# Transformer layer: gated linear attention, latent attention, merge and gated feed-forward

A Trainium2 kernel in Tile, and a series of changes to it. Each change is traced through the code, then its result is given.

The kernel runs one layer over 1024 tokens of width 1024: a normalisation, a gated linear attention branch, a latent attention branch with rotary keys, a gated merge of the two, and a gated feed-forward block. Most products are three matmuls on operands split into a high and a low part by ScalarE and VectorE, and several large projections use a seven-product block scheme with operand sums (`wino`, `gla_out` and the last loop). Python generators interleave the phases: each `run` or `back` issues one or more steps of a side phase between the products of the main one. Operands live in SBUF slots of shared tags (`u`, `h`, `wh`, `wl`, `raw`), partial sums in the PSUM tags `A` and `B`, and intermediate blocks in DRAM tiles such as `maD` and `omD`. Semaphores are generated from the order in which the code reads and writes each tile, and a slot returns to its tag when the last access of its tile is done.

## The inputs

The reference program's inputs, by name, type and shape:

~~~text
x: float32 [1, 1024, 1024]
positions: int32 [1, 1024]
pre_mix_norm: float32 [1, 1024]
w_in: float32 [1, 1024, 3792]
w_a2: float32 [1, 16, 512]
b_a2: float32 [1, 512]
gla_norm: float32 [1, 256]
w_o_gla: float32 [1, 1024, 1024]
q_norm: float32 [1, 384]
w_uq: float32 [1, 384, 1536]
kv_norm: float32 [1, 256]
w_ukv: float32 [1, 256, 2048]
w_o_mla: float32 [1, 1024, 1024]
w_gate: float32 [1, 1024, 2048]
b_gate: float32 [1, 2048]
w_out: float32 [1, 1024, 1024]
post_mix_norm: float32 [1, 1024]
pre_ffn_norm: float32 [1, 1024]
w_ffn_gate: float32 [1, 1024, 2816]
w_ffn_up: float32 [1, 1024, 2816]
w_ffn_down: float32 [1, 2816, 1024]
post_ffn_norm: float32 [1, 1024]
~~~

## The kernel

This version passes the check below. Parts that the changes do not touch are left out, as marked.

~~~python
import math
from contextlib import ExitStack
import concourse.bass as bass
import concourse.tile as tile
from concourse import mybir
F32 = mybir.dt.float32
F32R = mybir.dt.float32r
I32 = mybir.dt.int32
AF = mybir.ActivationFunctionType
ALU = mybir.AluOpType
AX = mybir.AxisListType
PSUM = bass.MemoryType.PSUM
DRAM = bass.MemoryType.DRAM
P = 128
D = 1024
KD = D // P
S = 1024
NT = S // P
H2 = 512
HEADS_A = 4
DV = 256
HEADS_B = 8
CQ = 3
CKV = 2
NOPE = 128
ROPE = 64
DFF = 2816
KF = DFF // P
KH = KF // 2
EPS = 1e-6
MASKED = -3.0e38
INV_FREQ_BITS = [
# ... lines 33 to 37 left out
G_PRE, G_PM, G_PF, G_PO, G_Q, G_KV, G_GLA, G_BG, G_INV, G_ONE = 0, 8, 16, 24, 32, 35, 37, 39, 55, 56
G_N = 57
C_ID, C_ONES, C_REV, C_CH = 0, 128, 256, 384
C_N = 414
NU = 34
NH = 15
NRAW = 12
NW = 7
NPRE = 16
HPRE = 14
def body(tc, a, out):
# ... lines 49 to 51 left out
    cp = ctx.enter_context(tc.tile_pool(name="cp", bufs=1))
    sp = ctx.enter_context(tc.tile_pool(name="sp", bufs=1))
    pp = ctx.enter_context(tc.tile_pool(name="pp", bufs=1, space=PSUM))
    dp = ctx.enter_context(tc.tile_pool(name="dp", bufs=1, space=DRAM))
    cnt = [0]
    def nm(s):
        cnt[0] += 1
        return f"{s}_{cnt[0]}"
    def U(shape, dt=F32, name="u"):
        return sp.tile(shape, dt, tag="u", name=nm(name), bufs=NU)
    def Hf(name="h", dt=F32, shape=(P, H2)):
        return sp.tile(list(shape), dt, tag="h", name=nm(name), bufs=NH)
    def A(shape=(P, 2, H2), name="pA"):
        return pp.tile(list(shape), F32, tag="A", name=nm(name), bufs=2)
    def B(shape=(P, H2), name="pB"):
        return pp.tile(list(shape), F32, tag="B", name=nm(name), bufs=4)
    def tiny(n, name="ty"):
        return sp.tile([P, n], F32, tag="tiny", name=nm(name), bufs=16)
    def mm(o, l, r, start, stop, skip=False):
        pe.matmul(o, l, r, start=start, stop=stop, skip_group_check=skip)
    def mm3(o, l, r, first, last, skip=False):
        mm(o, l[0], r[0], first, False, skip)
        mm(o, l[0], r[1], False, False, skip)
        mm(o, l[1], r[0], False, last, skip)
    def split(src, h, l):
        act.copy(h, src)
        dve.tensor_tensor(l, src, h.bitcast(F32), op=ALU.subtract)
    def wraw(src):
        n = src.shape[-1]
        raw = sp.tile([P, H2], F32, tag="raw", name=nm("raw"), bufs=NRAW)[:, :n]
        dma(raw, src)
        return raw
    def wop(src):
        n = src.shape[-1]
        h = sp.tile([P, H2], F32R, tag="wh", name=nm("wh"), bufs=NW)[:, :n]
        l = sp.tile([P, H2], F32R, tag="wl", name=nm("wl"), bufs=NW)[:, :n]
        split(src, h, l)
        return h, l
    def wload(src, n=P):
        res = []
        w = src.shape[-1]
        for c in range(0, w, H2):
            e = min(w, c + H2)
            h, l = wop(wraw(src[:, c:e]))
            for k in range((e - c) // n):
                res.append((h[:, k * n:(k + 1) * n], l[:, k * n:(k + 1) * n]))
        return res
    def cols(t, sl):
        return t[0][:, sl], t[1][:, sl]
    def proj(o, w, acts, sl):
        for kt, t in enumerate(acts):
            mm3(o, w[kt], cols(t, sl), kt == 0, kt == len(acts) - 1)
    HS = [slice(0, 512), slice(512, 1024)]
    ALL = slice(0, H2)
    def run(gen, n=1):
        if gen is not None:
            for _ in range(n):
                if next(gen, None) is None:
                    return
    def finish(gen):
        for _ in gen:
            pass
    bg = []
    def back(n=1):
        while bg and n > 0:
            if next(bg[0], None) is None:
                bg.pop(0)
            else:
                n -= 1
    cst = cp.tile([P, C_N], F32, name="cst")
    gn = cp.tile([P, G_N], F32, name="gn")
# ... lines 123 to 125 left out
    mhalf = cp.tile([P, 1], F32, name="mhalf")
    pool.memset(mhalf, -0.5)
    def g(c):
        return gn[:, c:c + 1]
    def rpow(dst, src, n):
        pool.tensor_tensor(dst, src, mhalf.broadcast_to([P, n]), op=ALU.pow)
# ... lines 132 to 149 left out
    csD = dp.tile([2, 32, 1024], F32, name="csD")
    cnD = dp.tile([5, P, 1024], F32, name="cnD")
    kpD = dp.tile([2, P, 1024], F32, name="kpD")
    crD = dp.tile([5, 2, P, H2], F32, name="crD")
    krD = dp.tile([64, 1024], F32, name="krD")
    oD = dp.tile([8, P, 1024], F32, name="oD")
    gD = dp.tile([7, 4, P, H2], F32, name="gD")
    soD = dp.tile([4, 4, P, H2], F32, name="soD")
    gaD = dp.tile([8, P, 1024], F32, name="gaD")
    maD = dp.tile([8, P, 1024], F32, name="maD")
    mgD = dp.tile([2, 8, P, H2], F32, name="mgD")
    gbD = dp.tile([8, P, 1024], F32, name="gbD")
    omD = dp.tile([8, P, 1024], F32, name="omD")
    x1D = dp.tile([2, 8, P, H2], F32, name="x1D")
    p1D = dp.tile([2, 16, P, H2], F32, name="p1D")
    hnD = dp.tile([8, P, 1024], F32, name="hnD")
    fD = dp.tile([8, KH, P, H2], F32, name="fD")
    sD = dp.tile([4, 4, P, KH * P], F32, name="sD")
    def rotary():
        R = lambda: Hf("rr", F32, (P, 256))
        pos = Hf("pos", I32, (P, 256))
        dma(pos, a["pos"])
        MAGIC = 1.5 * 2 ** 23
        TWO_PI = 2 * math.pi
# ... lines 174 to 176 left out
        def rnd(src, scale):
            t, o = R(), R()
            dve.tensor_scalar(t, src, scale, MAGIC, op0=ALU.mult, op1=ALU.add)
            dve.tensor_scalar(o, t, MAGIC, None, op0=ALU.subtract)
            return o
        def fma(n, c, add):
            o = R()
            dve.scalar_tensor_tensor(o, n, c, add, op0=ALU.mult, op1=ALU.add)
            return o
        def turns(m, step):
            c = (step / TWO_PI) % 1.0
            c = c - round(c)
            ch = round(c * 2 ** 12) / 2 ** 12
            f = R()
            dve.tensor_scalar(f, m, ch, None, op0=ALU.mult)
            r = rnd(f, 1.0)
            o = R()
            dve.tensor_tensor(o, f, r, op=ALU.subtract)
            return fma(m, c - ch, o)
        def wrap(v):
            n = rnd(v, 1.0 / TWO_PI)
            v = fma(n, -PI1, v)
            v = fma(n, -PI2, v)
            return fma(n, -PI3, v)
# ... lines 201 to 227 left out
        for q in range(4):
            dma(csD[0, :, q * 256:(q + 1) * 256], cosT[32 * q:32 * q + 32])
            dma(csD[1, :, q * 256:(q + 1) * 256], sinT[32 * q:32 * q + 32])
    bg.append(rotary())
    kps = [A(name="p_k"), A(name="p_k")] + [B(name="p_k") for _ in range(4)]
    kout = [kps[0][:, 0], kps[0][:, 1], kps[1][:, 0], kps[1][:, 1]] + kps[2:]
    xs, xg = [], []
    sq = U([P, 1024], name="sq")
    for kt in range(KD):
# ... lines 237 to 243 left out
        if kt == 0:
            dma(x[:, HS[1]], a["xT"][kt][:, HS[1]])
        for i, sl in enumerate(pieces):
            act.activation(h[:, sl], x[:, sl], AF.Copy, scale=g(G_PRE + kt))
            dve.scalar_tensor_tensor(l[:, sl], x[:, sl], g(G_PRE + kt), h[:, sl].bitcast(F32), op0=ALU.mult, op1=ALU.subtract)
# ... lines 249 to 254 left out
        else:
            s2 = U([P, 1024], name="s2")
            act.activation(s2, x, AF.Square)
            dve.tensor_tensor(sq, sq, s2, op=ALU.add)
        xs.append(x)
        xg.append((h, l))
        if kt == 0:
            dma(cst, a["cst"])
        else:
            back()
    rtok = cp.tile([P, NT], F32, name="rtok")
# ... lines 266 to 274 left out
    for kt in range(KD):
        for j in range(2):
            mm3(hps[:, j], wha[kt], cols(xg[kt], HS[j]), kt == 0, kt == KD - 1)
        if kt == 0:
            run(nrm[0])
            run(nrm[1])
        elif kt in (1, 3):
            run(nrm[0])
            run(nrm[1])
    back(10)
    hn = []
    for kt in range(KD):
        t = xs[kt]
        for j in range(2):
            dve.scalar_tensor_tensor(t[:, HS[j]], t[:, HS[j]], g(G_PRE + kt), rb[j], op0=ALU.mult, op1=ALU.mult)
        hn.append([])
        for j in range(2):
            hl = U([P, 2, H2], F32R, "hn")
            split(t[:, HS[j]], hl[:, 0], hl[:, 1])
            hn[kt].append((hl[:, 0], hl[:, 1]))
        dma(hnD[kt], t)
        if kt == 1:
# ... lines 297 to 311 left out
    rev = cp.tile([P, P + 30], F32R, name="rev")
    act.copy(rev, cst[:, C_REV:C_REV + P + 30])
    dec = cp.tile([P, HEADS_A, 2 * NT], F32, name="dec")
    def decays():
# ... lines 316 to 318 left out
        for t in range(NT + 1):
            if t < NT:
# ... lines 321 to 330 left out
                split(la, lh, ll)
            if prev is not None:
                u, (ph, pl) = t - 1, prev
                rv = B(name="p_rv")
# ... lines 335 to 352 left out
    def op4(srcs, name):
        res = []
        for s in srcs:
            hl = U([P, 2, H2], F32R, name)
            split(s, hl[:, 0], hl[:, 1])
            res.append((hl[:, 0], hl[:, 1]))
        return res
    def bprod(o, w, bop, first=True):
        h, l = w
        for k in range(4):
            ksl = slice(k * P, (k + 1) * P)
            mm3(o, (h[:, ksl], l[:, ksl]), bop[k], first and k == 0, k == 3, not first)
    def wino(ops, slot, groups, npre, par=0):
        kept = {}
        def prep(gi):
            wn, m0, m1, use = groups[gi]
            r = [[wraw(a[wn][m][:, i * H2:(i + 1) * H2]) for i in range(2)] for m in (m0, m1)]
            sa, sb = U([P, 2, H2], name="sa"), U([P, 2, H2], name="sb")
            d = dict(a11=r[0][0], a12=r[0][1], a22=r[1][1], s1=sa[:, 0], s2=sa[:, 1], s3=sb[:, 0], s4=sb[:, 1])
            if gi < npre:
                kept[gi] = Hf("p1")
                dma(kept[gi], p1D[slot, gi])
            if hasattr(use, "load"):
                for i in (1, 3, 2) if gi < npre else (0, 1, 3, 2):
                    use.load(i)
            dve.tensor_tensor(d["s1"], r[1][0], r[1][1], op=ALU.add)
            dve.tensor_tensor(d["s2"], d["s1"], r[0][0], op=ALU.subtract)
            dve.tensor_tensor(d["s3"], r[0][0], r[1][0], op=ALU.subtract)
            dve.tensor_tensor(d["s4"], r[0][1], d["s2"], op=ALU.subtract)
            return d
        pend = []
        def flush(depth):
            while len(pend) > depth:
                w, f = pend.pop(0)
                f(w)
        def task0(src, f):
            pend.append((wop(src), f))
            flush(2)
        def early1(gi):
            wn, m0, m1, use = groups[gi]
            r = [wraw(a[wn][m0][:, i * H2:(i + 1) * H2]) for i in range(2)]
            st = {}
            if hasattr(use, "load"):
                use.load(0)
            def f1(w):
                st["x"] = B(name="p_pre")
                bprod(st["x"], w, ops["b11"])
                p1 = Hf("p1")
                act.copy(p1, st["x"])
                dma(p1D[slot, gi], p1)
            def f2(w):
                bprod(st["x"], w, ops["b21"], False)
                use(0, st["x"])
            task0(r[0], f1)
            yield 1
            task0(r[1], f2)
            yield 1
        def full(gi, d, nxt, side):
            use = groups[gi][3]
            st = {}
            def banks():
                if (gi + par) % 2:
                    st["y"], st["z"], st["w"], st["x"] = [B(name="p_wb") for _ in range(4)]
                else:
                    q1, q2 = A(name="p_wa"), A(name="p_wa")
                    st["y"], st["z"], st["w"], st["x"] = q1[:, 0], q1[:, 1], q2[:, 0], q2[:, 1]
            def f1(w):
                banks()
                bprod(st["x"], w, ops["b11"])
                st["p1"] = Hf("p1")
                act.copy(st["p1"], st["x"])
            def f6(w):
                if gi < npre:
                    banks()
                    st["p1"] = kept.pop(gi)
                st["u2"], st["u3"] = Hf("u2"), Hf("u3")
                bprod(st["y"], w, ops["t2"])
                dve.tensor_tensor(st["u2"], st["y"], st["p1"], op=ALU.add)
            def f2(w):
                bprod(st["x"], w, ops["b21"], False)
                use(0, st["x"])
            def f7(w):
                bprod(st["y"], w, ops["t3"], False)
                dve.tensor_tensor(st["u3"], st["y"], st["p1"], op=ALU.add)
                if gi < npre:
                    c22()
            def f5(w):
                bprod(st["z"], w, ops["t1"])
                if gi >= npre:
                    c22()
            def c22():
                c = Hf("c22")
                dve.tensor_tensor(c, st["z"], st["u3"], op=ALU.add)
                use(3, c)
            def f4(w):
                bprod(st["w"], w, ops["t4"])
                dve.tensor_tensor(st["u3"], st["w"], st["u3"], op=ALU.add)
                use(2, st["u3"])
            def f3(w):
                bprod(st["z"], w, ops["b22"], False)
                dve.tensor_tensor(st["u2"], st["z"], st["u2"], op=ALU.add)
                use(1, st["u2"])
            res = None
            def task(src, f):
                task0(src, f)
                side(gi)
            if gi >= npre:
                task(d["a11"], f1)
            task(d["s2"], f6)
            if gi >= npre:
                task(d["a12"], f2)
            for n, f in ((("s3", f7), ("s1", f5)) if gi >= npre else (("s1", f5), ("s3", f7))):
                task(d[n], f)
            if nxt is not None:
                res = prep(nxt)
            task(d["a22"], f4)
            task(d["s4"], f3)
            return res
        def early():
            for gi in range(npre):
                yield from early1(gi)
            flush(0)
        def rest(side=lambda gi: None):
            d = prep(0)
            for gi in range(len(groups)):
                d = full(gi, d, gi + 1 if gi + 1 < len(groups) else None, side)
            flush(0)
        return early(), rest, lambda: flush(0)
    def t_ops(ops, b11, b12, b21, b22):
        t3 = Hf("t3")
        dve.tensor_tensor(t3, b22, b12, op=ALU.subtract)
        if len(ops["b22"]) < 4:
            ops["b22"] += op4([b22], "b22")
        yield 1
        dve.tensor_tensor(b12, b12, b11, op=ALU.subtract)
        dve.tensor_tensor(b22, b22, b12, op=ALU.subtract)
        ops["t2"] += op4([b22], "t2")
        ops["t3"] += op4([t3], "t3")
        ops["t1"] += op4([b12], "t1")
        dve.tensor_tensor(b21, b21, b22, op=ALU.subtract)
        ops["t4"] += op4([b21], "t4")
        yield 1
    def spilled_ops(ops, src):
        for p in range(4):
            blk = []
            for q, j in ((p, 0), (p, 1), (p + 4, 0), (p + 4, 1)):
                t = Hf("hb")
                dma(t, src[q][:, HS[j]])
                blk.append(t)
            yield 1
            yield from t_ops(ops, *blk)
    def load4(src):
        t = Hf("ld")
        dma(t, src)
        return op4([t], "ld")[0]
    def down_sums():
        for p in range(4):
            for c in range(0, KH * P, H2):
# ... lines 511 to 516 left out
                dve.tensor_tensor(a12, a12, a11, op=ALU.subtract)
                for i, t in enumerate((a22, a11, a21, a12)):
                    dma(sD[i, p][:, c:e], t)
                yield 1
    def out_sums():
        for p in range(4):
# ... lines 523 to 527 left out
            dve.tensor_tensor(a12, a12, a11, op=ALU.subtract)
            for i, t in enumerate((a22, a11, a21, a12)):
                dma(soD[i, p], t)
            yield 1
    def latent_norm(i):
        m0, n, gcol = ((0, CQ, G_Q), (CQ, CKV, G_KV))[i]
        for j in range(2):
            ts = []
            for m in range(m0, m0 + n):
                t = Hf("cl")
                dma(t, crD[m, j])
                ts.append(t)
            yield 1
            for k, t in enumerate(ts):
                act.activation(t, t, AF.Square)
                if k:
# ... lines 544 to 548 left out
            for m in range(m0, m0 + n):
                t = Hf("cl")
                dma(t, crD[m, j])
                ts.append(t)
            yield 1
            for k, t in enumerate(ts):
                dve.scalar_tensor_tensor(t, t, g(gcol + k), box[0], op0=ALU.mult, op1=ALU.mult)
                dma(cnD[m0 + k][:, HS[j]], t)
# ... lines 557 to 564 left out
    for j in range(2):
        t = Hf("cr")
        act.copy(t, pss[1][:, j])
        dma(crD[2, j], t)
    run(dgen)
    def rot_tables():
        c = U([P, 1024], name="cos")
        s = U([P, 1024], name="sin")
        for q in range(4):
            dma(c[32 * q:32 * q + 32], csD[0])
            dma(s[32 * q:32 * q + 32], csD[1])
        act.mul(s[0:64], s[0:64], -1.0)
        return c, s
    def rotary_key():
        for j in range(2):
            cs = Hf("kc"), Hf("ks")
            for i in range(2):
                for q in range(2):
                    dma(cs[i][32 * q:32 * q + 32], csD[i][:, HS[j]])
            ct, st = cs
            kr = Hf("kr")[0:64]
            dma(kr, krD[:, HS[j]])
# ... lines 587 to 591 left out
            dve.tensor_tensor(tmp[0:64], kx[0:64], st[0:64], op=ALU.mult)
            dve.tensor_tensor(kr, kr, ct[0:64], op=ALU.mult)
            yield 1
            dve.tensor_tensor(kr, kr, tmp[0:64], op=ALU.add)
            kph, kpl = Hf("kph", F32R), Hf("kpl", F32R)
            split(kr, kph[0:64], kpl[0:64])
            for i, t in enumerate((kph, kpl)):
                for q in range(4):
                    src = slice(32 * (q // 2), 32 * (q // 2) + 32)
                    dma(kpD[i, 32 * q:32 * q + 32, HS[j]], t[src].bitcast(F32))
            yield 1
    bg.append(rotary_key())
    kdm = [[U([P, NT, P], F32R, "kdm") for _ in range(2)] for _ in range(2)]
    qm = [[U([P, NT, P], F32R, "qm") for _ in range(2)] for _ in range(2)]
# ... lines 606 to 610 left out
    QS = P ** -0.5
    def gla_scan(hd, vh):
# ... lines 613 to 663 left out
        for t in range(NT):
            nxt = kvp(t + 1) if t + 1 < NT else None
            r = out(t, *cur)
            yield 1
            if r is not None:
                if todo is not None:
                    tr(*todo)
                todo = (t, r)
            cur = nxt
        yield 1
        tr(*todo)
    def v_proj(hd, vh):
        wv = wload(a["wv"][hd], DV)
        for t4 in range(2):
            ps = A((P, 4, DV), "p_v")
            for tt in range(4):
                for kt in range(KD):
                    mm3(ps[:, tt], cols(hn[kt][t4], slice(tt * P, (tt + 1) * P)), wv[kt], kt == 0, kt == KD - 1)
                if tt == 3:
                    vh.append((U([P, 4, DV], F32R, "vh"), U([P, 4, DV], F32R, "vl")))
                    split(ps, *vh[t4])
                yield 1
    def q_evict(ps):
        pv = ps.rearrange("p a (t e c) -> p (a t) e c", t=4, e=2)
        for e in range(2):
            csl = slice(64 * e, 64 * e + 64)
            act.activation(qm[e][0][:, :, csl], pv[:, :, e], AF.Copy, scale=QS)
            dve.scalar_tensor_tensor(qm[e][1][:, :, csl], pv[:, :, e], QS, qm[e][0][:, :, csl].bitcast(F32), op0=ALU.mult, op1=ALU.subtract)
    hops = dict(b11=[t[0] for t in hn[:4]], b21=[t[0] for t in hn[4:]], b22=[t[1] for t in hn[4:]],
                t1=[], t2=[], t3=[], t4=[])
    def lat_use(m0, m1):
        def use(i, src):
            t = Hf("cr")
            act.copy(t, src)
            dma(crD[(m0, m1)[i // 2], i % 2], t)
        return use
    def gate_use(m0, m1):
        def use(i, src):
            m = (m0, m1)[i // 2]
            t = Hf("gate")
            act.activation(t, src, AF.Sigmoid, bias=g(G_BG + m))
            dma((gaD[m] if m < 8 else gbD[m - 8])[:, HS[i % 2]], t)
        return use
    def og_use(m0, m1):
        o, f = {}, {}
        def load(i):
            o[i] = Hf("o")
            dma(o[i], oD[(m0, m1)[i // 2]][:, HS[i % 2]])
            if i == 1:
                f[0] = Hf("f11")
                dma(f[0], gD[0, m0])
        def use(i, src):
            t = Hf("sg")
            act.activation(t, src, AF.Silu)
            t2 = o.pop(i)
            dve.tensor_tensor(t, t, t2, op=ALU.mult)
            if i != 1:
                dma(gD[(0, 1, 1, 6)[i], m0], t)
            if i:
                f[i] = t
            if i == 1:
                b11, b12, b21, b22 = [f.pop(k) for k in range(4)]
                ta, tb = U([P, 2, H2], name="ta"), U([P, 2, H2], name="tb")
                dve.tensor_tensor(ta[:, 1], b12, b11, op=ALU.subtract)
                dve.tensor_tensor(tb[:, 0], b22, ta[:, 1], op=ALU.subtract)
                dve.tensor_tensor(ta[:, 0], b22, b12, op=ALU.subtract)
                dve.tensor_tensor(tb[:, 1], b21, tb[:, 0], op=ALU.subtract)
                for k, x in ((2, tb[:, 0]), (3, ta[:, 0]), (4, ta[:, 1]), (5, tb[:, 1])):
                    dma(gD[k, m0], x)
# ... lines 733 to 736 left out
    hgroups += [("wg", m, m + 4, og_use(m, m + 4)) for m in range(4)]
    hpre, hrest, hflush = wino(hops, 0, hgroups, HPRE)
    q_evict(pss[0])
    vs = [[] for _ in range(HEADS_A)]
    for _ in v_proj(0, vs[0]):
        run(dgen)
    for _ in range(4):
        run(hpre)
        run(dgen)
    finish(dgen)
    hflush()
    ggen = spilled_ops(hops, hnD)
    def all_sums():
        yield from down_sums()
        yield from out_sums()
    sums = all_sums()
    for hd in range(HEADS_A):
        if hd:
            w = wload(a["wq"][hd])
            ps = A(name="p_q")
            for j in range(2):
                proj(ps[:, j], w, [t[j] for t in hn], ALL)
                finish(sgen)
                back()
            q_evict(ps)
# ... lines 762 to 764 left out
                tsl = slice(2 * t2, 2 * t2 + 2)
                split(kF[t2][rsl, :, hd * P:(hd + 1) * P], kdm[e][0][rsl, tsl], kdm[e][1][rsl, tsl])
        fill = v_proj(hd + 1, vs[hd + 1]) if hd + 1 < HEADS_A else hpre
        sgen = gla_scan(hd, vs[hd])
        for i in range(NT + 2):
            run(sgen)
            run(fill)
            if 1 <= i < 9:
                run(sums)
            if hd == HEADS_A - 1 and i >= 5:
                run(ggen)
        if hd + 1 < HEADS_A:
            finish(fill)
            back(2)
    back(100)
    for _ in hpre:
        finish(sgen)
        run(ggen)
    finish(ggen)
    lgen = [x for i in range(2) for x in [latent_norm(i)]]
    def side(gi):
        if gi >= 2 and gi % 2 == 0:
            while lgen and next(lgen[0], None) is None:
                lgen.pop(0)
    hrest(side)
    for x in lgen:
        finish(x)
    osets = []
    def out_set(n, res):
        for p in range(4):
            res.append(load4(gD[n, p]))
            yield 1
    oload = out_set(0, osets)
    def gla_out():
        def weights(n, p):
            if n in (0, 1, 5):
                return a["wog"][2 * p + (n == 5)][:, HS[n > 0]]
            return soD[{2: 1, 3: 2, 4: 0, 6: 3}[n], p]
        def use(p, i, src):
            m, j = 2 * p + i // 2, i % 2
            ga = Hf("ga")
            dma(ga, gaD[m][:, HS[j]])
            dve.tensor_tensor(ga, src, ga, op=ALU.mult)
            dma(maD[m][:, HS[j]], ga)
        def halves():
            t = [U([P, 2, H2], name="po") for _ in range(2)]
            return [t[p // 2][:, p % 2] for p in range(4)]
        finish(oload)
        nxt, osets[:] = list(osets), []
        x = [A(name="p_wog") for _ in range(2)]
        x = [x[p // 2][:, p % 2] for p in range(4)]
        for n in range(7):
            ops, nxt = nxt, []
            loader = out_set(n + 1, nxt) if n < 6 else iter(())
            if n == 0:
                p1 = halves()
            elif n == 2:
                y, u2 = [B(name="p_wog") for _ in range(4)], halves()
            bank = x if n in (0, 1, 4, 6) else y
            for p in range(4):
                w = wload(weights(n, p))
                for k in range(4):
                    mm3(bank[p], w[k], ops[k], n in (0, 2, 4, 5) and k == 0, k == 3, n in (1, 3, 6))
                run(loader)
                yield 1
                if n == 0:
                    act.copy(p1[p], x[p])
                elif n == 1:
                    use(p, 0, x[p])
                elif n == 2:
                    dve.tensor_tensor(u2[p], y[p], p1[p], op=ALU.add)
                elif n == 3:
                    dve.tensor_tensor(p1[p], y[p], p1[p], op=ALU.add)
                elif n == 4:
                    t = Hf("c22")
                    dve.tensor_tensor(t, x[p], p1[p], op=ALU.add)
                    use(p, 3, t)
                elif n == 5:
                    dve.tensor_tensor(p1[p], y[p], p1[p], op=ALU.add)
                    use(p, 2, p1[p])
                else:
                    dve.tensor_tensor(u2[p], x[p], u2[p], op=ALU.add)
                    use(p, 1, u2[p])
            finish(loader)
    cn = []
    for i in range(5):
        t = U([P, 1024], name="cnf")
        dma(t, cnD[i])
        h, l = U([P, 1024], F32R, "cnh"), U([P, 1024], F32R, "cnl")
        split(t, h, l)
        cn.append((h, l))
    kp = []
    for i in range(2):
        t = U([P, 1024], F32R, "kp")
        dma(t.bitcast(F32), kpD[i])
        kp.append(t)
    ct, st = rot_tables()
    SC = (NOPE + ROPE) ** -0.5
    qs, vv, qn, kn = {}, {}, {}, {}
    def pair_prep(pr):
        w = wload(a["wqp"][pr])
        q2 = [U([P, 1024], F32R, "qs") for _ in range(2)]
        for j in range(2):
            ps = B(name="p_qp")
            proj(ps, w, cn[:CQ], HS[j])
            tt, r = Hf("qt"), Hf("qr")
            dve.tensor_tensor(tt[0:64], ps[64:128], st[0:64, HS[j]], op=ALU.mult)
            dve.tensor_tensor(tt[64:128], ps[0:64], st[64:128, HS[j]], op=ALU.mult)
            dve.tensor_tensor(r, ps, ct[:, HS[j]], op=ALU.mult)
            dve.tensor_tensor(r, r, tt, op=ALU.add)
            ql = Hf("ql", F32R)
            act.copy(q2[0][:, HS[j]], r)
            dve.tensor_copy(q2[1][:, HS[j]], r)
            dve.tensor_tensor(ql, r, q2[0][:, HS[j]].bitcast(F32), op=ALU.subtract)
            for b in (0, 64):
                dma(q2[0][b + 32:b + 64, HS[j]].bitcast(F32), ql[b:b + 32].bitcast(F32))
                dma(q2[1][b:b + 32, HS[j]].bitcast(F32), ql[b + 32:b + 64].bitcast(F32))
            yield 1
        for hh in range(2):
            qs[2 * pr + hh] = q2[hh]
        yield from head_prep(2 * pr)
        w = wload(a["wv2"][pr], DV)
        v = [(U([P, 4, DV], F32R, "v2h"), U([P, 4, DV], F32R, "v2l")) for _ in range(2)]
        vv[pr] = v
        for t2 in range(4):
            ps = B((P, 2, DV), "p_v2")
            for i in range(2):
                t = 2 * t2 + i
                for kt in range(CKV):
                    mm3(ps[:, i], cols(cn[CQ + kt], slice(t * P, (t + 1) * P)), w[kt], kt == 0, kt == CKV - 1)
            isl = slice(2 * (t2 % 2), 2 * (t2 % 2) + 2)
            split(ps, v[t2 // 2][0][:, isl], v[t2 // 2][1][:, isl])
            yield 1
    def head_prep(hd):
        for name, d, c in (("wqn", qn, cn[:CQ]), ("wkn", kn, cn[CQ:])):
            w = wload(a[name][hd])
            t = (U([P, 1024], F32R, "qnh"), U([P, 1024], F32R, "qnl"))
            d[hd] = t
            for j in range(2):
                ps = B(name="p_" + name)
                proj(ps, w, c, HS[j])
                split(ps, t[0][:, HS[j]], t[1][:, HS[j]])
                yield 1
    def qk(hd, blk):
        prs = []
        for i in (2 * blk, 2 * blk + 1):
# ... lines 911 to 916 left out
            for b in range(nb):
                o = ps[:, b, 0:cw]
                ksl = slice(b * cw, (b + 1) * cw)
                mm(o, qs[hd][:, qsl], kp[0][:, ksl], True, False)
                mm(o, qs[hd][:, qsl], kp[1][:, ksl], False, False)
                mm3(o, cols(qn[hd], qsl), cols(kn[hd], ksl), False, True)
            last = n - (nb - 1) * cw
# ... lines 924 to 932 left out
            dve.tensor_scalar(pf[:, 0:n], pf[:, 0:n], ri, None, op0=ALU.mult)
            prs.append(pf)
        return prs
    def pt(blk, prs):
        res = []
        for jp in range(blk + 1):
            tp = B((P, 2, 256), "p_pt")
            for jj in range(2):
                j = 2 * jp + jj
                for i in range(2):
                    if j <= 2 * blk + i:
                        pe.transpose(tp[:, jj, i * P:(i + 1) * P], prs[i][:, j * P:(j + 1) * P], ident)
            if jp == blk:
                dve.memset(tp[:, 1, 0:P], 0.0)
            th, tl = Hf("th", F32R, (P, 2, 256)), Hf("tl", F32R, (P, 2, 256))
            split(tp, th, tl)
            res.append((th, tl))
        return res
    def av(hd, blk, ptt):
        po = B((P, 256), "p_av")
        for j in range(2 * blk + 2):
            th, tl = ptt[j // 2]
            vsl = slice((hd % 2) * P, (hd % 2) * P + P)
            v2 = vv[hd // 2][j // 4]
            mm3(po, (v2[0][:, j % 4, vsl], v2[1][:, j % 4, vsl]), (th[:, j % 2], tl[:, j % 2]), j == 0, j == 2 * blk + 1)
        bsl = slice(blk * 256, blk * 256 + 256)
        omf = Hf("omf", F32, (P, 256))
        act.copy(omf, po)
        dma(omD[hd][:, bsl], omf)
    finish(pair_prep(0))
    def prep_all():
        yield from head_prep(1)
        for pr in range(1, HEADS_B // 2):
            yield from pair_prep(pr)
            yield from head_prep(2 * pr + 1)
    mops = dict(b11=[], b21=[], b22=[], t1=[], t2=[], t3=[], t4=[])
    def half0_ops():
        for n, k0 in (("b11", 0), ("b21", 4)):
            for kt in range(k0, k0 + 4):
                mops[n].append(load4(omD[kt][:, HS[0]]))
                if kt % 2:
                    yield 1
    h0gen = half0_ops()
    mgen = spilled_ops(mops, omD)
    need = {}
    n = 0
# ... lines 979 to 985 left out
    pend = None
    for s, (hd, blk) in enumerate(steps):
        if blk == 0 and hd:
            run(gen, need[hd] - done)
            done = max(done, need[hd])
        cur = (hd, blk, qk(hd, blk))
        if pend is not None:
            ptt = pt(pend[1], pend[2])
        tgt = min(total, (s + 2) * total // (len(steps) - 3))
        lim = need.get(hd + 1, total)
        k = max(0, min(tgt, lim) - done)
        run(gen, k)
        done += k
        if pend is not None:
            av(pend[0], pend[1], ptt)
        pend = cur
        if hd == HEADS_B - 1:
            run(oload)
    def merge_use(m0, m1):
        def use(i, src):
            m, j = (m0, m1)[i // 2], i % 2
            gb = Hf("gb")
            dma(gb, gbD[m][:, HS[j]])
            ma = Hf("ma")
            dma(ma, maD[m][:, HS[j]])
            dve.tensor_tensor(gb, src, gb, op=ALU.mult)
            dve.tensor_tensor(gb, gb, ma, op=ALU.add)
            dma(mgD[j, m], gb)
        return use
    for i, _ in enumerate(gla_out()):
        if i == 1:
            ptt = pt(pend[1], pend[2])
        elif i == 2:
            av(pend[0], pend[1], ptt)
        elif i >= 6 and i % 2 == 0:
            run(h0gen)
            run(mgen)
        elif i >= 6:
            run(mgen)
    finish(h0gen)
    finish(mgen)
    _, rest, _ = wino(mops, 0, [("wom", m, m + 1, merge_use(m, m + 1)) for m in range(0, 8, 2)], 0, 1)
    rest()
    def half_out(j, wname, acts, sl, nk, filler=None, mid=None, ahead=False):
        raw = [U([P, 2, H2], name="raw") for _ in range(4)]
        sq = Hf("sq")
        bank = {}
        def part(m, k0):
            if k0 == 0:
                bank[m] = B(name="p_" + wname)
            w = wload(a[wname][m][:, k0 * P:(k0 + 4) * P])
            for kt in range(k0, k0 + 4):
                mm3(bank[m], w[kt - k0], cols(acts[kt], sl), kt == 0, kt == nk - 1)
            if mid is not None:
                run(mid)
        for m in range(8):
            for i in range(3) if m == 0 and ahead else (m,) if m > 2 or not ahead else ():
                part(i, 0)
            part(m, 4)
            ps = bank.pop(m)
            dst = raw[m // 2][:, m % 2]
            act.copy(dst, ps)
            if m == 0:
                act.activation(sq, ps, AF.Square)
            else:
                t = Hf()
                act.activation(t, ps, AF.Square)
                dve.tensor_tensor(sq, sq, t, op=ALU.add)
            if filler is not None:
                filler(m)
        return [raw[m // 2][:, m % 2] for m in range(8)], [sq]
    def load_x(j):
        t = [U([P, 2, H2], name="xr") for _ in range(4)]
        for m in range(8):
            dma(t[m // 2][:, m % 2], a["xT"][m][:, HS[j]])
        return [t[m // 2][:, m % 2] for m in range(8)]
# ... lines 1062 to 1089 left out
    mp1 = []
    r0, s0 = half_out(0, "wout", mp, ALL, KD, lambda m: mp1.append(load4(mgD[1, m])), None, True)
    b11, b21 = [], []
    def chain0():
        yield from pre_ffn(0, r0, s0, x0)
        for k in range(4):
            b11.extend(op4([r0[k]], "b11"))
        yield 1
        for k in range(4):
            b21.extend(op4([r0[4 + k]], "b21"))
        yield 1
    c0 = chain0()
    def mid0():
        while True:
            for n in (1, 2, 1):
                run(c0, n)
                yield 1
    r1, s1 = half_out(1, "wout", mp1, ALL, KD, None, mid0())
    finish(c0)
    x1 = load_x(1)
    fops = dict(b11=b11, b21=b21, b22=[], t1=[], t2=[], t3=[], t4=[])
    def ffn_ops():
        yield from pre_ffn(1, r1, s1, x1)
        for p in range(4):
            yield from t_ops(fops, r0[p], r1[p], r0[p + 4], r1[p + 4])
    fgen = ffn_ops()
    sg = {}
    def gate_of(mp_):
        def use(i, src):
            t = Hf("sg")
            act.activation(t, src, AF.Silu)
            sg[mp_, i] = t
        return use
    def up_of(mp_, pre):
        f = {}
        def load(i):
            if i == 1 and pre:
                f[0] = Hf("f12")
                dma(f[0], fD[7, mp_])
        def use(i, src):
            t = sg.pop((mp_, i))
            dve.tensor_tensor(t, src, t, op=ALU.mult)
            if i or pre:
                dma(fD[(7, 0, 5, 6)[i], mp_], t)
            if i or not pre:
                f[i] = t
            if i == 1:
                b12, b11, b22, b21 = [f.pop(k) for k in range(4)]
                ta, tb = U([P, 2, H2], name="ta"), U([P, 2, H2], name="tb")
                dve.tensor_tensor(ta[:, 1], b12, b11, op=ALU.subtract)
                dve.tensor_tensor(tb[:, 0], b22, ta[:, 1], op=ALU.subtract)
                dve.tensor_tensor(ta[:, 0], b22, b12, op=ALU.subtract)
                dve.tensor_tensor(tb[:, 1], b21, tb[:, 0], op=ALU.subtract)
                for k, o in ((1, tb[:, 0]), (2, ta[:, 0]), (3, tb[:, 1]), (4, ta[:, 1])):
                    dma(fD[k, mp_], o)
# ... lines 1145 to 1147 left out
    for mp_ in range(KH):
        fgroups.append(("wfg", mp_, mp_ + KH, gate_of(mp_)))
        fgroups.append(("wfu", mp_, mp_ + KH, up_of(mp_, 2 * mp_ + 1 < NPRE)))
    def load_set(n, res):
        for k in range(KH):
            res.append(load4(fD[n, k]))
            yield 1
    early, rest, _ = wino(fops, 1, fgroups, NPRE)
    for _ in early:
        run(fgen)
    finish(fgen)
    nxt = []
    loader = load_set(0, nxt)
    cnt_side = [0]
    def side(gi):
        if gi == KF - 1:
            cnt_side[0] += 1
            if cnt_side[0] > 4:
                run(loader, 3)
    rest(side)
    H4 = H2 // 2
    QS4 = [slice(0, H4), slice(H4, H2)]
# ... lines 1170 to 1181 left out
    def weights(n, p):
        if n in (0, 6):
            k = n // 6
            return a["wfd"][2 * p][:, k * KH * P:(k + 1) * KH * P]
        if n == 3:
            return a["wfd"][2 * p + 1][:, KH * P:]
        return sD[{1: 1, 2: 2, 4: 0, 5: 3}[n], p]
    def prod(n, p, o, first, gens, sl=ALL):
        src = weights(n, p)
        for k0 in range(0, KH, 4):
            k1 = min(KH, k0 + 4)
            w = wload(src[:, k0 * P:k1 * P])
            for k in range(k0, k1):
                mm3(o[:, sl], w[k - k0], cols(ops[k], sl), first and k == 0, k == KH - 1, not first)
            for x in gens:
                run(x)
    def halves():
        t = [U([P, 2, H2], name="raw") for _ in range(2)]
        return [t[p // 2][:, p % 2] for p in range(4)]
    def square(box, src, sl=ALL):
        if not box:
            box.append(Hf("sq"))
            act.activation(box[0][:, sl], src, AF.Square)
        else:
            t = Hf("t")
            act.activation(t[:, sl], src, AF.Square)
            dve.tensor_tensor(box[0][:, sl], box[0][:, sl], t[:, sl], op=ALU.add)
    raw0, raw1, sq0, sq1 = [None] * 8, [None] * 8, [], []
    ln0 = None
    finish(loader)
    for n in range(7):
        ops, nxt = nxt, []
        loader = load_set(n + 1, nxt) if n < 6 else iter(())
        if n == 0:
            xb = [A(name="p_wfd") for _ in range(2)]
            xb = [xb[p // 2][:, p % 2] for p in range(4)]
        elif n in (1, 3, 4):
            yb = [B(name="p_wfd") for _ in range(4)]
        bank = xb if n in (0, 6) else yb
        if n in (0, 1, 2, 3, 6):
            dst = halves()
        if n == 0:
            p1 = dst
        elif n == 1:
            u2 = dst
        elif n == 2:
            u3 = dst
        elif n == 6:
            c11 = dst
        for p in range(4 if n < 6 else 2):
            prod(n, p, bank[p], n in (0, 1, 3, 4), (loader, ln0))
            if n == 0:
                act.copy(p1[p], bank[p])
            elif n in (1, 2):
                dve.tensor_tensor(dst[p], bank[p], p1[p], op=ALU.add)
            elif n == 3:
                dve.tensor_tensor(dst[p], bank[p], u3[p], op=ALU.add)
                raw1[2 * p + 1] = dst[p]
                square(sq1, dst[p])
            elif n == 4:
                dve.tensor_tensor(u3[p], bank[p], u3[p], op=ALU.add)
                raw0[2 * p + 1] = u3[p]
                square(sq0, u3[p])
            elif n == 5:
                dve.tensor_tensor(u2[p], bank[p], u2[p], op=ALU.add)
                raw0[2 * p] = u2[p]
                square(sq0, u2[p])
            else:
                square(sq1, bank[p])
                act.copy(c11[p], bank[p])
                raw1[2 * p] = c11[p]
        finish(loader)
        if n == 5:
            ln0 = last_norm(0, raw0, sq0)
# ... lines 1256 to 1282 left out
    def last(p, q, gens):
        sl = QS4[q]
        prod(6, p, xb[p], False, gens, sl)
        t = Hf("t")
        act.activation(t[:, sl], xb[p][:, sl], AF.Square)
        act.copy(c11[p][:, sl], xb[p][:, sl])
        raw1[2 * p] = c11[p]
        if p < 3:
            dve.tensor_tensor(sq1[:, sl], sq1[:, sl], t[:, sl], op=ALU.add)
        return t
# ... lines 1293 to 1302 left out
def _blocks(w, cols=128):
    import numpy as np
    k, m = w.shape
    return np.ascontiguousarray(w.reshape(k // 128, 128, m // cols, cols).transpose(2, 1, 0, 3).reshape(m // cols, 128, (k // 128) * cols))
def layout(inputs):
# ... lines 1308 to 1347 left out
    gn[:, G_INV] = np.tile(np.array(INV_FREQ_BITS, np.uint32).view(np.float32), 4)
# ... lines 1349 to 1358 left out
def kernel(**inputs):
# ... lines 1360 to 1364 left out
    for name, t in layout(inputs).items():
        arrays[f"in_{name}_dram"] = t
        aps[name] = nc.dram_tensor(f"in_{name}_dram", t.shape, mybir.dt.from_np(t.dtype), kind="ExternalInput").ap()
    out = nc.dram_tensor("out_0_dram", (8, 128, 1024), F32, kind="ExternalOutput").ap()
# ... lines 1369 to 1374 left out
~~~

## The check

Each version is built for the chip and then run in the instruction-level simulator with its race detector on. The run must end, and the outputs must be finite and agree with the reference within bounds. A version can fail by a data race (a PSUM bank conflict among them), a semaphore race, a deadlock, NaN or inf, wrong values, a read of memory that it has not written, or a refusal by the build. The simulator fills memory that was never written with NaN and refuses most reads of bytes that still belong to an earlier tile. Tile gives a tile its slot at its first write; tiles of one tag take their slots in the order in which the code first writes them, while other ready work may be reordered; a deadlock over slots is found when the kernel is built.

## Change 1, to the kernel above

This one passes the check and is taken as given; a later change starts from it.

~~~diff
--- before.py
+++ after.py
@@ -461,8 +461,8 @@
             task(d["s2"], f6)
             if gi >= npre:
                 task(d["a12"], f2)
-            for n, f in ((("s3", f7), ("s1", f5)) if gi >= npre else (("s1", f5), ("s3", f7))):
-                task(d[n], f)
+            for k, f in ((("s3", f7), ("s1", f5)) if gi >= npre else (("s1", f5), ("s3", f7))):
+                task(d[k], f)
             if nxt is not None:
                 res = prep(nxt)
             task(d["a22"], f4)
~~~

## Change 2, to the kernel above

~~~diff
--- before.py
+++ after.py
@@ -1012,19 +1012,23 @@
             dve.tensor_tensor(gb, gb, ma, op=ALU.add)
             dma(mgD[j, m], gb)
         return use
-    for i, _ in enumerate(gla_out()):
+    early, rest, mflush = wino(mops, 0, [("wom", m, m + 1, merge_use(m, m + 1)) for m in range(0, 8, 2)], 4, 1)
+    gout = gla_out()
+    for i in range(8):
+        run(gout)
         if i == 1:
             ptt = pt(pend[1], pend[2])
         elif i == 2:
             av(pend[0], pend[1], ptt)
-        elif i >= 6 and i % 2 == 0:
+        elif i > 3:
             run(h0gen)
+    for i, _ in enumerate(early):
+        run(mgen)
+    mflush()
+    for i, _ in enumerate(gout):
+        if i % 2:
             run(mgen)
-        elif i >= 6:
-            run(mgen)
-    finish(h0gen)
     finish(mgen)
-    _, rest, _ = wino(mops, 0, [("wom", m, m + 1, merge_use(m, m + 1)) for m in range(0, 8, 2)], 0, 1)
     rest()
     def half_out(j, wname, acts, sl, nk, filler=None, mid=None, ahead=False):
         raw = [U([P, 2, H2], name="raw") for _ in range(4)]
~~~

The change computes the first two products of all four `wom` groups after eight steps of `gla_out`, and spreads `mgen` over those products and the remaining steps. Two things are to be checked: whether every half of `maD` that `merge_use` reads in `early` is written by then, `maD[6]` included, and whether the `u` slots can hold `mops` beside `gla_out`'s `p1`, `u2` and operand sets.

`gla_out` reaches `yield 1` after each product and before its eviction. Eight calls of `run(gout)` issue the products of `n` = 0 and 1 for all four `p`, but only seven evictions. The eighth call stops before `use(p, 0, x[p])` with `p` = 3, where `m` is 6 and `j` is 0: the store of `maD[6][:, HS[0]]`.

`early` then runs to its end. Its `flush(0)` runs group 3's `f2`, which calls `use(0, st["x"])` of `merge_use(6, 7)`. There `dma(ma, maD[6][:, HS[0]])` loads 128 × 512 elements that no earlier line wrote. The loop over `gout` stores them only afterwards, so the load waits for nothing and takes the NaN fill. A chip would merge whatever HBM held.

The `u` slots suffice. During `early`, `p1` holds 2, set 2 holds 4 and `mops` at most 8 + 11, together 25 of 34. Afterwards `b11` and `b21` are free: 20 of `mops`, 4 of `p1` and `u2` and two sets of 4 make 32.

Verdict: it produces NaN or inf.

Result: the version produced NaN or inf.

~~~text
NonfiniteError: maD_80 has 65536 nan elements, 100%
~~~

## Change 3, on top of change 1

This one passes the check and is taken as given; later changes start from it.

~~~diff
--- before.py
+++ after.py
@@ -407,11 +407,11 @@
             yield 1
             task0(r[1], f2)
             yield 1
-        def full(gi, d, nxt, side):
+        def full(n, gi, d, nxt, side):
             use = groups[gi][3]
             st = {}
             def banks():
-                if (gi + par) % 2:
+                if (n + par) % 2:
                     st["y"], st["z"], st["w"], st["x"] = [B(name="p_wb") for _ in range(4)]
                 else:
                     q1, q2 = A(name="p_wa"), A(name="p_wa")
@@ -455,7 +455,7 @@
             res = None
             def task(src, f):
                 task0(src, f)
-                side(gi)
+                side(n)
             if gi >= npre:
                 task(d["a11"], f1)
             task(d["s2"], f6)
@@ -472,10 +472,11 @@
             for gi in range(npre):
                 yield from early1(gi)
             flush(0)
-        def rest(side=lambda gi: None):
-            d = prep(0)
-            for gi in range(len(groups)):
-                d = full(gi, d, gi + 1 if gi + 1 < len(groups) else None, side)
+        def rest(side=lambda n: None, order=None):
+            order = order or range(len(groups))
+            d = prep(order[0])
+            for n, gi in enumerate(order):
+                d = full(n, gi, d, order[n + 1] if n + 1 < len(groups) else None, side)
             flush(0)
         return early(), rest, lambda: flush(0)
     def t_ops(ops, b11, b12, b21, b22):
@@ -786,7 +787,16 @@
         if gi >= 2 and gi % 2 == 0:
             while lgen and next(lgen[0], None) is None:
                 lgen.pop(0)
-    hrest(side)
+    def side2(n):
+        side(n)
+        if n == 10 and not tabs:
+            tabs.extend(rot_tables())
+            for i in range(2):
+                t = U([P, 1024], F32R, "kp")
+                dma(t.bitcast(F32), kpD[i])
+                kp.append(t)
+    tabs, kp = [], []
+    hrest(side2, [0, 1, 10, 11, 12, 13] + list(range(2, 10)))
     for x in lgen:
         finish(x)
     osets = []
@@ -826,7 +836,6 @@
                 for k in range(4):
                     mm3(bank[p], w[k], ops[k], n in (0, 2, 4, 5) and k == 0, k == 3, n in (1, 3, 6))
                 run(loader)
-                yield 1
                 if n == 0:
                     act.copy(p1[p], x[p])
                 elif n == 1:
@@ -845,6 +854,7 @@
                 else:
                     dve.tensor_tensor(u2[p], x[p], u2[p], op=ALU.add)
                     use(p, 1, u2[p])
+                yield 1
             finish(loader)
     cn = []
     for i in range(5):
@@ -853,12 +863,7 @@
         h, l = U([P, 1024], F32R, "cnh"), U([P, 1024], F32R, "cnl")
         split(t, h, l)
         cn.append((h, l))
-    kp = []
-    for i in range(2):
-        t = U([P, 1024], F32R, "kp")
-        dma(t.bitcast(F32), kpD[i])
-        kp.append(t)
-    ct, st = rot_tables()
+    ct, st = tabs
     SC = (NOPE + ROPE) ** -0.5
     qs, vv, qn, kn = {}, {}, {}, {}
     def pair_prep(pr):
@@ -1012,19 +1017,23 @@
             dve.tensor_tensor(gb, gb, ma, op=ALU.add)
             dma(mgD[j, m], gb)
         return use
-    for i, _ in enumerate(gla_out()):
+    early, rest, mflush = wino(mops, 0, [("wom", m, m + 1, merge_use(m, m + 1)) for m in range(0, 8, 2)], 4, 1)
+    gout = gla_out()
+    for i in range(8):
+        run(gout)
         if i == 1:
             ptt = pt(pend[1], pend[2])
         elif i == 2:
             av(pend[0], pend[1], ptt)
-        elif i >= 6 and i % 2 == 0:
+        elif i > 3:
             run(h0gen)
+    for i, _ in enumerate(early):
+        run(mgen)
+    mflush()
+    for i, _ in enumerate(gout):
+        if i % 2:
             run(mgen)
-        elif i >= 6:
-            run(mgen)
-    finish(h0gen)
     finish(mgen)
-    _, rest, _ = wino(mops, 0, [("wom", m, m + 1, merge_use(m, m + 1)) for m in range(0, 8, 2)], 0, 1)
     rest()
     def half_out(j, wname, acts, sl, nk, filler=None, mid=None, ahead=False):
         raw = [U([P, 2, H2], name="raw") for _ in range(4)]
~~~

## Change 4, on top of change 3

~~~diff
--- before.py
+++ after.py
@@ -411,7 +411,7 @@
             use = groups[gi][3]
             st = {}
             def banks():
-                if (n + par) % 2:
+                if (gi + par) % 2:
                     st["y"], st["z"], st["w"], st["x"] = [B(name="p_wb") for _ in range(4)]
                 else:
                     q1, q2 = A(name="p_wa"), A(name="p_wa")
@@ -455,7 +455,7 @@
             res = None
             def task(src, f):
                 task0(src, f)
-                side(n)
+                side(gi)
             if gi >= npre:
                 task(d["a11"], f1)
             task(d["s2"], f6)
@@ -836,6 +836,7 @@
                 for k in range(4):
                     mm3(bank[p], w[k], ops[k], n in (0, 2, 4, 5) and k == 0, k == 3, n in (1, 3, 6))
                 run(loader)
+                yield 1
                 if n == 0:
                     act.copy(p1[p], x[p])
                 elif n == 1:
@@ -1017,23 +1018,19 @@
             dve.tensor_tensor(gb, gb, ma, op=ALU.add)
             dma(mgD[j, m], gb)
         return use
-    early, rest, mflush = wino(mops, 0, [("wom", m, m + 1, merge_use(m, m + 1)) for m in range(0, 8, 2)], 4, 1)
-    gout = gla_out()
-    for i in range(8):
-        run(gout)
+    for i, _ in enumerate(gla_out()):
         if i == 1:
             ptt = pt(pend[1], pend[2])
         elif i == 2:
             av(pend[0], pend[1], ptt)
-        elif i > 3:
+        elif i >= 6 and i % 2 == 0:
             run(h0gen)
-    for i, _ in enumerate(early):
-        run(mgen)
-    mflush()
-    for i, _ in enumerate(gout):
-        if i % 2:
             run(mgen)
+        elif i >= 6:
+            run(mgen)
+    finish(h0gen)
     finish(mgen)
+    _, rest, _ = wino(mops, 0, [("wom", m, m + 1, merge_use(m, m + 1)) for m in range(0, 8, 2)], 0, 1)
     rest()
     def half_out(j, wname, acts, sl, nk, filler=None, mid=None, ahead=False):
         raw = [U([P, 2, H2], name="raw") for _ in range(4)]
~~~

The change keys `banks` and `side` to the group number again, and restores `gla_out`'s yield before the eviction and the `wom` groups without early products; the reordered `hrest` stays. Two things are to be checked: whether the `u` slots can hold `tabs` and `kp` from group 10 beside `hops`, `sa`, `sb`, `ta` and `tb`, and whether `banks` still alternates tags `A` and `B` along the new order.

`hrest` reads 20 tiles of `hops`, four of `b22` and sixteen of `t1` to `t4`. `sa` and `sb` of two groups take 4, `ta` and `tb` 2, `tabs` and `kp` 4: 30 of 34 `u` slots. The order 0, 1, 10, 11, 12, 13, 2 to 9 alternates even and odd, and so do tags `A` and `B`.

`gla_out` now yields twice per `p`, because the `yield 1` behind the eviction stays. The twelve `mgen` steps, at `i` = 6 to 17, therefore end behind the eviction of `n` = 2, `p` = 0. All 28 tiles of `mops` are written by then and kept for `rest`. Two of `p1`, the first of `u2` and three of set 3 make 34.

The eviction of `p` = 2 needs `u2`'s second tile. `p1` and `u2` are held until `n` = 5 and 6. Set 3 is freed by the products of `n` = 3, but those of `p` = 2 and 3 wait until `y[2]` and `y[3]` are evicted, and set 3's fourth tile queues behind `u2`'s. The four weights of `n` = 3 and three of `n` = 4 fill the seven `wh` slots, so no later product starts, those of `rest` included. The circle is closed.

Verdict: it deadlocks.

Result: the version deadlocked.

~~~text
DeadlockException: Deadlock detected!
Tile wh_2309_10230 (needed by I-10232, InstTensorCopy from kernel.py::77) is waiting for a slot of tag 'wh' of pool 'sp' (bufs=7); all of that tag's slots are held by wh_2268_10047, wh_2273_10071, wh_2278_10095, wh_2283_10119, wh_2288_10143, wh_2295_10172, wh_2302_10201.
[cut]
~~~

## Change 5, on top of change 3

~~~diff
--- before.py
+++ after.py
@@ -455,7 +455,7 @@
             res = None
             def task(src, f):
                 task0(src, f)
-                side(n)
+                side(gi)
             if gi >= npre:
                 task(d["a11"], f1)
             task(d["s2"], f6)
~~~

The change passes the group number instead of the position to `side`, so `side2` and the `latent_norm` steps in `hrest` follow group numbers in the reordered list. Two things are to be checked: whether the `u` slots can hold `tabs` and `kp` from group 10 beside `hops`, `sa`, `sb` and `og_use`'s `ta` and `tb`, and whether `latent_norm` reads each `crD` block only after `lat_use` has written it.

Group 10 stands at position 2, so `n == 10` in `side2` now holds there, in the first of that group's five calls. `hrest` keeps 20 tiles of `hops`: four of `b22` and sixteen of `t1` to `t4`. `sa` and `sb` of two groups take 4, and `ta` and `tb` 2, because a group's pair is written and stored before the next group's. With `tabs` and `kp` the sum is 30 of `NU` = 34. The background writers of `csD` and `kpD` have ended by `back(100)`, which stands before `hrest`.

Group number and position differ by 8 or by 4, and groups 0 and 1 stay in front, so `gi >= 2 and gi % 2 == 0` holds for exactly the calls that the position selected. The first such call follows group 10's `flush(2)`, which ran group 1's `f4` and thus `use(2)`; with `use(0)` from `hpre`, the blocks of half 0 are stored, and the first step loads only that half. The second call follows `f3`, hence `use(1)`, the last store. `crD[2]` was stored earlier by its own loop.

Verdict: it passes the check.

Result: the version passed the check.
